# A change to a kernel

A Trainium2 kernel in Tile. Each change is traced through the code before it is run; then its result is given, and at the end why.

## The inputs

From the reference program:

~~~python
D_MODEL = 1024
BATCH = 1
SEQ = 1024
DEPTH = 1
D_MIX = D_MODEL
HEAD_DIM = 64
D_ATTN = D_MIX // 2
N_Q_HEADS = D_ATTN // HEAD_DIM
N_KV_HEADS = 2
Q_PER_KV = N_Q_HEADS // N_KV_HEADS
WINDOW = 128
BLOCK = WINDOW
D_SSM = D_MIX - D_ATTN
SSM_GROUP = 16
N_SSM_GROUPS = D_SSM // SSM_GROUP
STATE = 64
D_KV = N_KV_HEADS * HEAD_DIM
D_IN = D_ATTN + 2 * D_KV + D_SSM
D_FF = ((8 * D_MODEL // 3 + 127) // 128) * 128
N_MOD = 9
EPS = 1e-6
kernel_name = "hybrid_swa_sinks_s5_macaron_sandwich_adaln"
~~~

The reference program's inputs, by name, type and shape:

~~~text
x: float32 [1, 1024, 1024]
c: float32 [1, 1024]
w_ada: float32 [1, 1024, 9216]
b_ada: float32 [1, 9216]
g_pre_ff1: float32 [1, 1024]
g_post_ff1: float32 [1, 1024]
w1_gate: float32 [1, 1024, 2816]
w1_up: float32 [1, 1024, 2816]
w1_down: float32 [1, 2816, 1024]
g_pre_mix: float32 [1, 1024]
g_post_mix: float32 [1, 1024]
w_in: float32 [1, 1024, 1280]
attn_sinks: float32 [1, 8]
ssm_a_re: float32 [1, 32, 64]
ssm_a_im: float32 [1, 32, 64]
ssm_log_step: float32 [1, 32]
ssm_b_re: float32 [1, 32, 64, 16]
ssm_b_im: float32 [1, 32, 64, 16]
ssm_c_re: float32 [1, 32, 16, 64]
ssm_c_im: float32 [1, 32, 16, 64]
ssm_d: float32 [1, 512]
ssm_w_glu: float32 [1, 512, 512]
ssm_b_glu: float32 [1, 512]
g_attn_out: float32 [1, 512]
g_ssm_out: float32 [1, 512]
w_out: float32 [1, 1024, 1024]
g_pre_ff2: float32 [1, 1024]
g_post_ff2: float32 [1, 1024]
w2_gate: float32 [1, 1024, 2816]
w2_up: float32 [1, 1024, 2816]
w2_down: float32 [1, 2816, 1024]
~~~

## The kernel

This version passes the check below. Parts that the changes do not touch are left out, as marked.

~~~python
from contextlib import ExitStack
import numpy as np
import concourse.bass as bass
import concourse.tile as tile
from concourse import mybir
from concourse.masks import make_identity
from concourse._compat import with_exitstack
F32 = mybir.dt.float32
F32R = mybir.dt.float32r
I32 = mybir.dt.int32
AF = mybir.ActivationFunctionType
ALU = mybir.AluOpType
MUL, ADD, SUB, MAX, MIN = ALU.mult, ALU.add, ALU.subtract, ALU.max, ALU.min
P = 128
D = 1024
NK = 8
NT = 8
FF = 2816
NF = FF // P
EPS = 1e-6
NH = 8
BIG = 12582912.0
NEG = -1.0e30
@with_exitstack
def tile_layer(ctx: ExitStack, tc: tile.TileContext, a: dict, out: bass.AP, stage: str = "all"):
    nc = tc.nc
    pe, act, dve, pool, sp = nc.tensor, nc.scalar, nc.vector, nc.gpsimd, nc.sync
    cp = ctx.enter_context(tc.tile_pool(name="consts", bufs=1))
    sb = ctx.enter_context(tc.tile_pool(name="slots", bufs=1))
    sm = ctx.enter_context(tc.tile_pool(name="small", bufs=4))
    ps = ctx.enter_context(tc.tile_pool(name="banks", bufs=1, space=bass.MemoryType.PSUM))
    dr = ctx.enter_context(tc.tile_pool(name="dram", bufs=1, space=bass.MemoryType.DRAM))
    uid = [0]
    def slot(tag, shape, dt=F32):
        uid[0] += 1
        return sb.tile([P] + list(shape), dt, tag=tag, name=f"{tag}_{uid[0]}")
    def bank(tag, shape=(512,)):
        uid[0] += 1
        return ps.tile([P] + list(shape), F32, tag=tag, name=f"{tag}_{uid[0]}")
    def small(n, name):
        uid[0] += 1
        return sm.tile([P, n], F32, tag=f"s_{name}_{n}", name=f"s{uid[0]}")
    class Rot:
        def __init__(self, *tags):
            self.tags, self.i = tags, 0
        def __call__(self):
            t = self.tags[self.i % len(self.tags)]
            self.i += 1
            return t
    def names(c, *idx):
        return tuple(f"{c}{i}" for i in idx)
    def split(hi, lo, src):
        act.copy(hi, src)
        dve.tensor_tensor(lo, src, hi.bitcast(F32), op=SUB)
    def mm3(psum, wh, wl, xh, xl, first, last):
        pe.matmul(psum, wh, xh, start=first, stop=False)
        pe.matmul(psum, wh, xl, start=False, stop=False)
        pe.matmul(psum, wl, xh, start=False, stop=last)
    tr_rot = Rot("b6", "b7")
    o_rot = Rot(*names("h", *range(8)))
    ident = cp.tile([P, P], F32, name="ident")
    make_identity(nc, ident)
    ones = cp.tile([P, 2], F32, name="ones")
    pool.memset(ones, 1.0)
    cols = cp.tile([P, 136], F32, name="cols")
    modc = cp.tile([P, 72], F32, name="modc")
    gsc = cp.tile([P, 3, 8], F32, name="gsc")
    ggc = cp.tile([P, 3, 8], F32, name="ggc")
    r8 = cp.tile([P, 16], F32, name="r8")
    rstd_a, rstd_s, ss_a = (cp.tile([P, 8], F32, name=x) for x in ("rstd_a", "rstd_s", "ss_a"))
    sink = cp.tile([P, NH], F32, name="sink")
    crow = slot("c0", [D])
    sp.dma_start(crow, a["c"].partition_broadcast(P))
    act.activation(crow, crow, AF.Silu)
# ... lines 75 to 78 left out
    x_d = [a["x"], dr.tile([NT, P, D], F32, name="x1_d"), dr.tile([NT, P, D], F32, name="x2_d"), out]
    row_d = dr.tile([3, D], F32, name="row_d")
    e_d = dr.tile([4, P, 4, 2, P], F32, name="e_d")
    f_d = dr.tile([4, P, 2, 4, P], F32, name="f_d")
    tw_d = dr.tile([4, P, 2, 512], F32, name="tw_d")
    kp_d = dr.tile([512, 240], F32, name="kp_d")
    g_ds = [dr.tile([NF // 2, 7, P, 512], F32, name=f"g_d{i}") for i in range(2)]
    def rsqrt(v, n):
        s, y = small(n, "rss"), small(n, "rsy")
        act.activation(s, v, AF.Sqrt)
        dve.reciprocal(y, s)
        dve.scalar_tensor_tensor(s, y, -0.5, y, op0=MUL, op1=MUL)
        dve.tensor_tensor(s, s, v, op=MUL)
        dve.scalar_tensor_tensor(y, s, 1.5, y, op0=ADD, op1=MUL)
        return y
    def rstd_of(ss, n, count):
        v = small(n, "rsv")
        dve.tensor_scalar(v, ss, 1.0 / count, EPS, op0=MUL, op1=ADD)
        return rsqrt(v, n)
    def row_rstd(src, junk):
        ss = small(1, "ss")
        act.activation(junk, src, AF.Square, accum_out=ss)
        return rstd_of(ss, 1, D)
    def ada_load(j, tag):
        w = slot(tag, [D])
        sp.dma_start(w, a["w_ada"][j])
        return w
    def ada_block(j, w):
        return dve.tensor_tensor_reduce(w, w, crow, 1.0, b_ada[:, j : j + 1], MUL, ADD, modc[:, j : j + 1])
    def ada_late(j, w):
        pool.tensor_tensor(w, w, crow, op=MUL)
        return lambda: act.activation(w, w, AF.Identity, accum_out=modc[:, j : j + 1])
    def mod(v):
        return modc[:, 8 * v : 8 * v + 8]
    def gate_row(n, v, half):
        g = ggc[:, n, :]
        if half:
            dve.scalar_tensor_tensor(g, mod(v), 0.5, gains[:, 2 * n + 1, :], op0=MUL, op1=MUL)
        else:
            dve.tensor_tensor(g, mod(v), gains[:, 2 * n + 1, :], op=MUL)
        pool.dma_start(row_d[n].rearrange("(k p) -> p k", p=P), g)
    def scale_cols(n, v, ks=slice(0, 8)):
        dve.scalar_tensor_tensor(gsc[:, n, ks], mod(v)[:, ks], 1.0, gains[:, 2 * n, ks], op0=ADD, op1=MUL)
    def load_row(n, tag):
        r = slot(tag, [D])
        sp.dma_start(r, row_d[n].partition_broadcast(P))
        return r
    def turned(xs, b):
        pt = bank(tr_rot(), [4, P])
        for kk in range(4):
            k = 4 * b + kk
            pe.transpose(pt[:, kk, :], xs[:, k * P : (k + 1) * P], ident)
        return pt
    def to_hf(t, xs, hf, *ns):
        for b, n in enumerate(ns):
            pt = turned(xs, b)
            for kk in range(4):
                k = 4 * b + kk
                dst = hf[k][:, t * P : (t + 1) * P]
                if n is None and b == 0:
                    act.copy(dst, pt[:, kk, :])
                elif n is None:
                    dve.tensor_copy(dst, pt[:, kk, :])
                elif b == 0:
                    act.activation(
                        dst, pt[:, kk, :], AF.Identity, scale=gsc[:, n, k : k + 1], bias=mod(3 * n)[:, k : k + 1]
                    )
                else:
                    dve.tensor_scalar(
                        dst, pt[:, kk, :], gsc[:, n, k : k + 1], mod(3 * n)[:, k : k + 1], op0=MUL, op1=ADD
                    )
    def by_j(x, c, n):
        return x.rearrange("p (j c) -> p j c", j=8)[:, :, c : c + n]
    def to_mix(t, xs, stage, b, i):
        pt = turned(xs, b)
        for kk in range(4):
            k = 4 * b + kk
            dst, src = by_j(stage[k], 16 * i, 16), pt[:, kk, :].rearrange("p (j l) -> p j l", j=8)
            scale, shift = gsc[:, 1, k : k + 1], mod(3)[:, k : k + 1]
            if b == 0:
                act.activation(dst, src, AF.Identity, scale=scale, bias=shift)
            else:
                dve.tensor_scalar(dst, src, scale, shift, op0=MUL, op1=ADD)
    def split_mix(ts, stage, hm, ks):
        for k in ks:
            split(*(by_j(x[k], 16 * ts[0], 16 * len(ts)) for x in hm), by_j(stage[k], 0, 16 * len(ts)))
    def epilogue(n, t, f, grow, x_tag, j_tag, g_tag, normed, eng=dve):
        xt, junk, g = slot(x_tag, [D]), slot(j_tag, [D]), slot(g_tag, [D])
        sp.dma_start(xt, x_d[n][t])
        r = row_rstd(f, junk)
        eng.tensor_tensor(g, f, grow, op=MUL)
        dve.scalar_tensor_tensor(xt, g, r[:, 0:1], xt, op0=MUL, op1=ADD)
        sp.dma_start(x_d[n + 1][t], xt)
        if normed:
            r = row_rstd(xt, f)
            act.activation(f, xt, AF.Identity, scale=r[:, 0:1])
    def epilogue_half(n, t, f, grow, x_tag, j_tag, g_tag, normed):
        xt, junk, g = slot(x_tag, [D]), slot(j_tag, [D]), slot(g_tag, [D])
        sp.dma_start(xt, x_d[n][t])
        halves = slice(0, 512), slice(512, D)
        ss = small(2, "ssh")
        lo, hi = halves
        act.activation(junk[:, hi], f[:, hi], AF.Square, accum_out=ss[:, 1:2])
        pool.tensor_tensor(g[:, hi], f[:, hi], grow[:, hi], op=MUL)
        dve.tensor_scalar(ss[:, 1:2], ss[:, 1:2], 1.0 / D, EPS, op0=MUL, op1=ADD)
        def finish():
            act.activation(junk[:, lo], f[:, lo], AF.Square, accum_out=ss[:, 0:1])
            dve.tensor_tensor(g[:, lo], f[:, lo], grow[:, lo], op=MUL)
            v = small(1, "ssv")
            dve.scalar_tensor_tensor(v, ss[:, 0:1], 1.0 / D, ss[:, 1:2], op0=MUL, op1=ADD)
            r = rsqrt(v, 1)
            if normed:
                dve.scalar_tensor_tensor(xt, g, r[:, 0:1], xt, op0=MUL, op1=ADD)
                sp.dma_start(x_d[n + 1][t], xt)
                r = row_rstd(xt, f)
                act.activation(f, xt, AF.Identity, scale=r[:, 0:1])
            else:
                for h, eng in zip(halves, (sp, act)):
                    dve.scalar_tensor_tensor(xt[:, h], g[:, h], r[:, 0:1], xt[:, h], op0=MUL, op1=ADD)
                    eng.dma_start(x_d[n + 1][t][:, h], xt[:, h])
        return finish
    class Weights:
        ORDER = ("1", "6", "2", "5", "7", "3", "4")
        def __init__(self, w, first_tags):
            self.w = w
            self.first_tags = first_tags
            self.seq = [(u, m) for u in range(2, NF) for m in self.ORDER]
            self.raw, self.state, self.ops, self.n = {}, {}, {}, 0
            self.r_rot = Rot(*names("r", 0, 1, 2, 3))
            self.w_rot = Rot(*names("w", 0, 1, 2, 3))
            self.t_rot = Rot("t0", "t1")
        def load(self, u, c):
            if u >= NF or (u, c) in self.raw:
                return
            r = slot(self.r_rot(), [2, 512])
            sp.dma_start(r, self.w[u // 2, u % 2, c])
            self.raw[u, c] = r
            self.state.setdefault(u, {})
        def first(self, c):
            for u in range(2):
                self.load(u, c)
                for f in range(2):
                    op = slot(self.w_rot() if c == 0 else self.first_tags[2 * u + f], [2, 512], F32R)
                    split(op[:, 0], op[:, 1], self.raw[u, c][:, f])
                    self.ops[u, f, c] = op
        def conv(self, upto):
            while self.n < min(upto, len(self.seq)):
                u, m = self.seq[self.n]
                for i in range(2):
                    self.load(u, i)
                r0, r1, st = self.raw[u, 0], self.raw[u, 1], self.state[u]
                b11, b12, b21, b22 = r0[:, 0], r0[:, 1], r1[:, 0], r1[:, 1]
                if m == "6":
                    dve.tensor_tensor(b11, b12, b11, op=SUB)
                    st["t2"] = slot(self.t_rot(), [512])
                    dve.tensor_tensor(st["t2"], b22, b11, op=SUB)
                if m == "7":
                    dve.tensor_tensor(b12, b22, b12, op=SUB)
                if m == "4":
                    dve.tensor_tensor(st["t2"], b21, st["t2"], op=SUB)
                src = {"1": b11, "6": st.get("t2"), "2": b21, "5": b11, "7": b12, "3": b22, "4": st.get("t2")}[m]
                op = slot(self.w_rot(), [2, 512], F32R)
                split(op[:, 0], op[:, 1], src)
                self.ops[u, m] = op
                self.n += 1
                if m == "4":
                    for i in range(2):
                        self.load(u + 2, i)
    A_OF = {"1": "a11", "2": "a12", "3": "s4", "4": "a22", "5": "s1", "6": "s2", "7": "s3"}
    class GateUp:
        def __init__(self, n, wt, hf, slots, eng):
            self.g_d, self.wt, self.hf, self.slots, self.eng = g_ds[n // 2], wt, hf, slots, eng
            self.pb_rot = Rot(*names("b", 0, 1, 2, 3, 4, 5))
            self.A, self.pb, self.st = {}, {}, {}
        def q(self, r, c, k):
            return self.hf[4 * c + k][:, 512 * r : 512 * r + 512]
        def put(self, name, k, src):
            o = slot(self.slots[name][k], [2, 512], F32R)
            split(o[:, 0], o[:, 1], src)
            self.A.setdefault(name, []).append(o)
        def block(self, r, c, k):
            self.put(f"a{r + 1}{c + 1}", k, self.q(r, c, k))
        def s12(self):
            q = self.q
            for k in range(4):
                dve.tensor_tensor(q(1, 1, k), q(1, 0, k), q(1, 1, k), op=ADD)
                self.put("s1", k, q(1, 1, k))
                pool.tensor_tensor(q(1, 0, k), q(0, 0, k), q(1, 0, k), op=SUB)
            for k in range(4):
                dve.tensor_tensor(q(1, 1, k), q(1, 1, k), q(0, 0, k), op=SUB)
                self.put("s2", k, q(1, 1, k))
                pool.tensor_tensor(q(0, 1, k), q(0, 1, k), q(1, 1, k), op=SUB)
        def s34(self):
            for k in range(4):
                self.put("s3", k, self.q(1, 0, k))
            for k in range(4):
                self.put("s4", k, self.q(0, 1, k))
        def first(self, r, c, between=None):
            for k in range(4):
                x = self.A[f"a{r + 1}{c + 1}"][k]
                for u in range(2):
                    for f in range(2):
                        if c == 0 and k == 0:
                            self.pb[r, u, f] = bank(f"b{4 * r + 2 * u + f}")
                        w = self.wt.ops[u, f, c][:, :, k * P : (k + 1) * P]
                        mm3(self.pb[r, u, f], w[:, 0], w[:, 1], x[:, 0], x[:, 1], c == 0 and k == 0, c == 1 and k == 3)
                if between:
                    between(k)
        def first_done(self, r):
            for f in range(2):
                s = slot(o_rot(), [512])
                act.activation(s, self.pb[r, 0, f], AF.Silu)
                dve.tensor_tensor(s, s, self.pb[r, 1, f], op=MUL)
                self.result(0, r, f, s)
            if r == 1:
                self.sums(0, [slot(o_rot(), [512]) for _ in range(4)])
        def result(self, pair, r, f, s):
            self.st[r, f] = s
            if (r, f) != (1, 0):
                sp.dma_start(self.g_d[pair, {(0, 0): 0, (0, 1): 1, (1, 1): 3}[r, f]], s)
        def sums(self, pair, dst):
            a11, a12, a21, a22 = (self.st[i] for i in ((0, 0), (0, 1), (1, 0), (1, 1)))
            s1, s2, s3, s4 = dst
            for m, d, x, y, op in ((7, s3, a11, a21, SUB), (5, s1, a21, a22, ADD), (6, s2, s1, a11, SUB), (3, s4, a12, s2, SUB)):
                self.eng.tensor_tensor(d, x, y, op=op)
                sp.dma_start(self.g_d[pair, m - 1], d)
        def rest(self, hook):
            U = {}
            wt = self.wt
            def step(u, m):
                op, x = wt.ops.pop((u, m)), self.A[A_OF[m]]
                st = U.setdefault(u, {})
                pb = bank(self.pb_rot())
                for k in range(4):
                    wk = op[:, :, k * P : (k + 1) * P]
                    mm3(pb, wk[:, 0], wk[:, 1], x[k][:, 0], x[k][:, 1], k == 0, k == 3)
                def done(r, f, src):
                    if u % 2 == 0:
                        act.activation(src, src, AF.Silu)
                        st[r, f] = src
                    else:
                        s = U[u - 1][r, f]
                        dve.tensor_tensor(s, s, src, op=MUL)
                        self.result(u // 2, r, f, s)
                def new(key):
                    st[key] = slot(o_rot(), [512])
                    return st[key]
                def add(dst, x):
                    dve.tensor_tensor(dst, x, pb, op=ADD)
                    return dst
# ... lines 329 to 350 left out
    NH_F = NF // 2
    PRODUCTS = ("1", "2", "5", "6", "3", "7")
    def down(n, wd, then, hook, last):
        g_d = g_ds[n // 2]
        ns = len(PRODUCTS) * NH_F
        L, R, raw, ops, late_ops, last_raw, last_ops = {}, {}, {}, {}, {}, {}, {}
# ... lines 357 to 362 left out
        def upto(key, n_, most, f):
            while state[key] < min(n_, most):
                f(state[key])
                state[key] += 1
        def load(s):
            m, i = PRODUCTS[s // NH_F], s % NH_F
            g = slot(raw_rots[0 if s < 4 else 1 if m != "7" else 2](), [512])
            sp.dma_start(g, g_d[i, int(m) - 1])
            raw[s] = g
            if m in "12":
                if m == "1":
                    L[i] = slot(f"a{i}", [2, 512])
                tc.keep_in_program_order(sp.dma_start(L[i][:, int(m) - 1], wd[i, int(m) - 1, :, 0]))
            elif m in "56":
                if m == "5":
                    R[i] = slot(f"a{16 + i}", [2, 512])
                tc.keep_in_program_order(sp.dma_start(R[i][:, int(m) - 5], wd[i, int(m) - 5, :, 1]))
        def sums(s):
            m, i = PRODUCTS[s // NH_F], s % NH_F
            if m == "5":
                pool.tensor_tensor(L[i][:, 0], R[i][:, 0], L[i][:, 0], op=SUB)
            elif m == "6":
                pool.tensor_tensor(L[i][:, 0], R[i][:, 1], L[i][:, 0], op=SUB)
            elif m == "3":
                pool.tensor_tensor(L[i][:, 1], L[i][:, 1], L[i][:, 0], op=SUB)
            elif m == "7":
                pool.tensor_tensor(R[i][:, 0], R[i][:, 1], R[i][:, 0], op=SUB)
        def conv(s):
            m, i = PRODUCTS[s // NH_F], s % NH_F
            upto("load", s + 1, ns, load)
            upto("sum", s + 3, min(ns, state["load"]), sums)
            src = {"1": L[i][:, 0], "2": L[i][:, 1], "5": L[i][:, 0], "6": L[i][:, 0]}.get(m)
            if src is None:
                src = R[i][:, "73".index(m)]
            g = raw.pop(s)
            x, w = slot(a_rot(), [2, 512], F32R), slot(w_rot(), [2, 512], F32R)
            split(x[:, 0], x[:, 1], g)
            split(w[:, 0], w[:, 1], src)
            ops[s] = (x, w)
            upto("load", s + 7 if s > 3 else s + 5, ns, load)
        def last_load(s):
            t, c, nc_ = pieces[s]
            g = slot(piece_rot(), [nc_, P])
            sp.dma_start(g, g_d[c : c + nc_, 3, :, t * P : (t + 1) * P].rearrange("i p t -> p i t"))
            last_raw[s] = g
        def last_conv(s):
            upto("lload", s + 1, len(pieces), last_load)
            g = last_raw.pop(s)
            x = slot(last_rot(), [2, pieces[s][2], P], F32R)
            split(x[:, 0], x[:, 1], g)
            last_ops[s] = x
            upto("lload", s + 3, len(pieces), last_load)
        f = [None] * NT
        lo, hi = slice(0, 512), slice(512, D)
# ... lines 417 to 462 left out
        for s, (t, c, nc_) in enumerate(pieces):
            upto("lconv", s + 3, len(pieces), last_conv)
            x = last_ops.pop(s)
            if c == 0:
                pb = bank(pb_rot())
                y = f[4 + t]
                tags = (f"q{t % 2}", "w3" if t < 2 else "q2", ("r0", "r2", "r3", "q3")[t])
                finish = epilogue_half(n, 4 + t, y, grow, *tags, then is not None)
            for i in range(nc_):
                w = late_ops[c + i]
                mm3(pb, x[:, 0, i], x[:, 1, i], w[:, 0], w[:, 1], c + i == 0, c + i == NH_F - 1)
            if c + nc_ == NH_F:
                dve.tensor_tensor(y[:, lo], y[:, lo], pb, op=ADD)
                finish()
                if then is not None:
                    todo.extend(then(f, 4 + t))
            if todo:
                todo.pop(0)()
# ... lines 481 to 483 left out
    AT = (1, 1, 0, 1, 0, 1, 0, 1, 0, 1, 0, 1)
    mb = Rot(*names("b", *range(8)))
    class Stream:
        def __init__(self, items, r_rot, ahead):
            self.items, self.r_rot, self.ahead = items, r_rot, ahead
            self.raw, self.ready, self.i = {}, {}, 0
        def load(self, upto):
            while self.i < min(upto, len(self.items)):
                ap, shape = self.items[self.i][:2]
                r = slot(self.r_rot(), shape)
                sp.dma_start(r, ap)
                self.raw[self.i] = r
                self.i += 1
        def conv(self, i):
            if i >= len(self.items) or i in self.ready:
                return
            self.load(i + 1)
            ap, shape, th, tl, *gain = self.items[i]
            hi, lo = slot(th, shape, F32R), slot(tl, shape, F32R)
            r = self.raw.pop(i)
            if gain:
                act.activation(hi, r, AF.Identity, scale=gain[0])
                dve.scalar_tensor_tensor(lo, r, gain[0], hi.bitcast(F32), op0=MUL, op1=SUB)
            else:
                split(hi, lo, r)
            self.ready[i] = (hi, lo)
            self.load(i + 1 + self.ahead)
        def get(self, i):
            self.conv(i)
            return self.ready.pop(i)
    QKV = (0, 2, 1, 3, 4, 5)
    def mix_streams():
        sets = [("w2", "w3"), ("w0", "w1"), ("q4", "q3"), ("q0", "q1"), ("q2", "q5"), ("q6", "q7")]
        ins = [(a["w_qkv"][i], [NK, P], *sets[j]) for j, i in enumerate(QKV)]
        us = [(a["w_u"][i], [2, 512], f"q{2 * i}", f"q{2 * i + 1}") for i in range(4)]
        outs = [("a24", "a25"), ("a26", "a27"), ("w0", "w1"), ("w2", "w3")]
        outs2 = outs[:2] + [("a0", "a1"), ("a2", "a3")]
        late = [(a["w_out"][i], [D], *outs[i], g_attn[:, i : i + 1]) for i in range(4)]
        late += [(a["w_glu"][i], [4, P], f"h{4 + 2 * (i % 2)}", f"h{5 + 2 * (i % 2)}") for i in range(4)]
        shares = [(a["w_out"][4 + i], [D], *outs2[i], g_ssm[:, i : i + 1]) for i in range(4)]
        return Stream(ins, Rot(*names("r", 2, 3, 0, 1)), 3), Stream(us, Rot("w2", "w3"), 1), Stream(late, Rot("a14", "a15", "a14", "a15", "r0", "c0", "r0", "c0"), 1), Stream(shares, Rot(*names("w", 0, 1, 2, 3)), 3)
    def mix(hm, st, st_u, late, shares, todo, start):
        def hk(k, lo):
            return hm[lo][k]
        kT, vT = slot("a16", [D]), slot("a17", [D])
        qT = [slot(f"a{18 + m}", [D]) for m in range(4)]
        v_hi, v_lo = slot("a22", [NT, P], F32R), slot("a23", [NT, P], F32R)
        dsts = [kT, vT] + qT
        wq = {}
        def project(i, hf):
            wh, wl = wq[i]
            pb = bank(mb(), [8, 64])
            for k in range(NK):
                xh, xl = (hk(k, lo).rearrange("p (j c) -> p j c", j=8)[:, :, 64 * hf : 64 * hf + 64] for lo in range(2))
                mm3(pb, wh[:, k, :], wl[:, k, :], xh, xl, k == 0, k == NK - 1)
            blocks = dsts[i][:, 512 * hf : 512 * hf + 512].rearrange("p (t j l) -> p t j l", t=4, j=8)
            act.mul(blocks, pb.rearrange("p j (t l) -> p t j l", t=4), 0.125 if i >= 2 else 1.0)
            if i == 1:
                pt = bank(mb(), [4, P])
                for k in range(4):
                    t = 4 * hf + k
                    pe.transpose(pt[:, k, :], vT[:, t * P : (t + 1) * P], ident)
                split(v_hi[:, 4 * hf : 4 * hf + 4, :], v_lo[:, 4 * hf : 4 * hf + 4, :], pt)
        for j, i in enumerate(QKV):
            wq[i] = st.get(j)
            st.conv(j + 1)
            project(i, 0)
            if todo and j < 2:
                for f in todo[: 4 if j == 0 else None]:
                    f()
                todo = todo[4:]
# ... lines 555 to 560 left out
        A = {}
        def at_scores(t):
            nk = 1 if t == 0 else 2
            p2 = [slot(x, [2, 2, 256]) for x in (("a26", "a27"), ("a17", "c0"))[t % 2]]
            pr = {4 * kv + m: p2[m // 2][:, kv, m % 2] for kv in range(2) for m in range(4)}
            mx = small(8, "mx")
            ks = slice((2 - nk) * P, 256)
            for mp in range(2):
                pb = [bank(mb(), [2, 256]) for _ in range(2)]
                for m in (2 * mp, 2 * mp + 1):
                    for kv in range(2):
                        rows = slice(64 * kv, 64 * kv + 64)
                        pe.matmul(
                            pb[kv][:, m % 2, ks],
                            qT[m][rows, t * P : (t + 1) * P],
                            kT[rows, (t + 1 - nk) * P : (t + 1) * P],
                            start=True,
                            stop=True,
                        )
# ... lines 580 to 597 left out
        def at_turn(t):
            nk = 1 if t == 0 else 2
            pr = A.pop(t)
            A[t] = {}
            for kv in range(2):
                for b in range(2 - nk, 2):
                    pt = bank(mb(), [4, P])
                    for m in range(4):
                        pe.transpose(pt[:, m, :], pr[4 * kv + m][:, b * P : (b + 1) * P], ident)
                    A[t][kv, b] = ph, pl = slot(o_rot(), [512], F32R), slot(o_rot(), [512], F32R)
                    split(ph, pl, pt.rearrange("p m q -> p (m q)"))
# ... lines 609 to 627 left out
        def ss_load(q):
            e = slot(f"q{q % 2}", [4, 2, P])
            tw = slot(f"q{2 + q % 2}", [2, 512])
            f = slot(f"q{4 + q % 2}", [2, 4, P])
            tt = slot(f"q{6 + q % 2}", [8, P])
            sp.dma_start(e, e_d[q])
            sp.dma_start(tw, tw_d[q])
            for j in range(8):
                src = kp_d[q * P : (q + 1) * P, 112 - 16 * j : 240 - 16 * j].rearrange("(g h) w -> h g w", g=8)
                sp.dma_start(tt[16 * j : 16 * j + 16], src)
            sp.dma_start(f, f_d[q])
            B[q] = dict(e=e, tw=tw, f=f, t=tt)
        def at(n):
            if 3 <= n < NT + 3:
                at_values(n - 3)
            if 2 <= n < NT + 2:
                at_turn(n - 2)
            if n < NT:
                at_scores(n)
        wu, un = [], []
        def project_u(j):
            pb = bank(mb())
            for k in range(NK):
                hh, hl = (hk(k, lo)[:, j * P : (j + 1) * P] for lo in range(2))
                wh, wl = (w[:, k % 2, :] for w in wu[k // 2])
                pe.matmul(pb, hh, wh, start=k == 0, stop=False)
                pe.matmul(pb, hh, wl, start=False, stop=False)
                pe.matmul(pb, hl, wh, start=False, stop=k == NK - 1)
            for q in range(4):
                act.copy(un[q][:, :, j, :], pb[:, q * P : (q + 1) * P].rearrange("p (g h) -> p g h", g=8))
# ... lines 658 to 673 left out
        B = {}
# ... lines 675 to 689 left out
        W = [slot(t, [2, 512]) for t in names("a", 4, 5, 6)]
# ... lines 691 to 714 left out
            def v3(x):
                return x.rearrange("p (g c) -> p g c", g=4)[:, :, 0 : P - 1]
# ... lines 717 to 745 left out
        def y_split(q):
            y_hl[q] = tuple(slot(t, [D], F32R) for t in names("q", *((0, 2), (4, 6), (1, 3), (5, 7))[q]))
            split(*y_hl[q], y_t[q])
        acc = []
        def out_a(t):
            acc.append(slot(("r1", "r2", "r3", "a14", "a15", "a4", "a5", "a6")[t], [D]))
            tk = slice(t * P, (t + 1) * P)
            for dh in range(2):
                dk = slice(dh * 512, dh * 512 + 512)
                pb = bank(mb())
                for m in range(4):
                    mm3(pb, mix_a[0][m][:, tk], mix_a[1][m][:, tk], wo[m][0][:, dk], wo[m][1][:, dk], m == 0, m == 3)
                dve.tensor_scalar(acc[t][:, dk], pb, rstd_a[:, t : t + 1], None, op0=MUL)
        wo, mix_a = [], []
        def more(n):
            if n < NT + 3:
                at(n)
            if n == NT + 2:
                late.load(1)
                dve.tensor_copy(rstd_a, rstd_of(ss_a, 8, 512))
                mix_a.extend([slot(f"a{16 + 4 * i + m}", [D], F32R) for m in range(4)] for i in range(2))
                for m in range(4):
                    split(mix_a[0][m], mix_a[1][m], ag[m])
                wo.extend(late.get(i) for i in range(4))
            return n + 1
        ss_load(1)
# ... lines 772 to 782 left out
        ss_load(3)
        while n < NT + 3:
            n = more(n)
        ss_state(3)
# ... lines 787 to 789 left out
        y_split(0)
        y_split(1)
        out_a(2)
        out_a(3)
        ss_out(3)
        for t in range(4, 8):
            out_a(t)
        y_split(2)
        y_split(3)
        shares.load(4)
        late.conv(4)
        late.conv(5)
        if stage == "ypre":
            for q in range(4):
                sp.dma_start(out[q], y_t[q])
            return None
        mix_s = [[slot(f"a{16 + 2 * m + i}", [D], F32R) for i in range(2)] for m in range(4)]
        sqs = slot("a7", [D])
        y_rot, s_rot = Rot("t0", "t1", "h0", "h1"), Rot("h2", "h3")
        for m in range(4):
            gh, gl = late.get(4 + m)
            for hf in range(2):
                tk = slice(hf * 512, hf * 512 + 512)
                pb = bank(mb())
                for k in range(4):
                    mm3(pb, gh[:, k, :], gl[:, k, :], y_hl[k][0][:, tk], y_hl[k][1][:, tk], k == 0, k == 3)
                y2 = slot(y_rot(), [512])
                act.activation(y2, pb, AF.Sigmoid, bias=b_glu[:, m : m + 1])
                dve.tensor_tensor(y2, y2, y_t[m][:, tk], op=MUL)
                split(mix_s[m][0][:, tk], mix_s[m][1][:, tk], y2)
                if m == 0:
                    act.activation(sqs[:, tk], y2, AF.Square)
                else:
                    s2 = slot(s_rot(), [512])
                    act.activation(s2, y2, AF.Square)
                    pool.tensor_tensor(sqs[:, tk], sqs[:, tk], s2, op=ADD)
            if m < 2:
                late.conv(6 + m)
            shares.conv(m)
        wo = [shares.get(i) for i in range(4)]
        grow = load_row(1, "a12")
        hf = [slot(f"q{k}", [D]) for k in range(NK)]
        g2 = start(hf)
        wt = g2.wt
        x_rot = Rot("a10", "a11")
        def turn(t):
            to_hf(t, acc[t], hf, 2, 2)
        for t in range(NT):
            tk = slice(t * P, (t + 1) * P)
            pbs = [bank(f"b{(2 * t + dh) % 6}") for dh in range(2)]
            for dh, pb in enumerate(pbs):
                dk = slice(dh * 512, dh * 512 + 512)
                for m in range(4):
                    mm3(pb, mix_s[m][0][:, tk], mix_s[m][1][:, tk], wo[m][0][:, dk], wo[m][1][:, dk], m == 0, m == 3)
            if t == 0:
                pc = bank(tr_rot(), [8])
                for i in range(NT):
                    pe.matmul(pc[:, i : i + 1], sqs[:, i * P : (i + 1) * P], ones[:, 0:1], start=True, stop=True)
                dve.tensor_copy(rstd_s, rstd_of(pc, 8, 512))
            for dh, pb in enumerate(pbs):
                dk = slice(dh * 512, dh * 512 + 512)
                dve.scalar_tensor_tensor(acc[t][:, dk], pb, rstd_s[:, t : t + 1], acc[t][:, dk], op0=MUL, op1=ADD)
            epilogue(1, t, acc[t], grow, x_rot(), "a13", ("c0", "a8")[t % 2], True, pool)
            if t >= 3:
                turn(t - 3)
            if t == 3:
                for u in range(2):
                    wt.load(u, 0)
            if t == 5:
                for u in range(2):
                    wt.load(u, 1)
                wt.first(0)
            if t >= 6:
                for k in range(3) if t == 6 else (3,):
                    g2.block(0, 0, k)
        if stage == "mix":
            return None
        g2.first(0, 0, lambda k: turn({0: 5, 2: 6}[k]) if k % 2 == 0 else None)
        for k in range(4):
            g2.block(0, 1, k)
        wt.first(1)
        g2.first(0, 1, lambda k: turn(7) if k == 1 else None)
        for k in range(4):
            g2.block(1, 0, k)
        g2.first(1, 0)
        for k in range(4):
            g2.block(1, 1, k)
        return g2
    def prep_steps():
        spr = ctx.enter_context(tc.tile_pool(name="ssm", bufs=1))
        V = {}
        def T(name, shape=(16,)):
            if name not in V:
                V[name] = spr.tile([P] + list(shape), F32, name=name)
            return V[name]
# ... lines 885 to 995 left out
        def cmul(dr_, di_, ar, ai, br, bi, tm, neg):
            pool.tensor_tensor(dr_, ar, br, op=MUL)
            pool.tensor_tensor(tm, ai, bi, op=MUL)
            pool.tensor_tensor(dr_, dr_, tm, op=SUB)
            pool.tensor_tensor(di_, ar, bi, op=MUL)
            pool.tensor_tensor(tm, ai, br, op=MUL)
            pool.tensor_tensor(di_, di_, tm, op=ADD)
            if neg:
                dve.tensor_scalar(di_, di_, -1.0, None, op0=MUL)
        def step_e(q):
            gs = slice(4 * q, 4 * q + 4)
            G = {}
            def compute():
                G["g"] = gr, gi = [slot(t, [4, 8, 16]) for t in ("q3", "q4")]
                tm = slot("q5", [4, 8, 16])
                sh = [P, 4, 8, 16]
                rv, bb = V["rv"], V["bb"]
                pr, pi = (rv[:, i, gs, :].unsqueeze(3).broadcast_to(sh) for i in range(2))
                br, bi = (bb[:, i, gs, :].unsqueeze(2).broadcast_to(sh) for i in range(2))
                cmul(gr, gi, pr, pi, br, bi, tm, False)
            def products():
                et = slot("c0", [4, 2, P])
                for ri, g in enumerate(G["g"]):
                    pt = bank(tr_rot(), [4, P])
                    for k in range(4):
                        pe.transpose(pt[:, k, :], g[:, k].rearrange("p j h -> p (j h)"), ident)
                    act.copy(et[:, :, ri, :], pt)
                pool.dma_start(e_d[q], et)
            return compute, products
        def step_f(q):
            gs = slice(4 * q, 4 * q + 4)
            G = {}
            def compute():
# ... lines 1029 to 1037 left out
                if q == 0:
                    pool.memset(bd, 0.0)
                    z = slot("c0", [4, 112])
                    pool.memset(z, 0.0)
                    pool.dma_start(kp_d.rearrange("(p g) w -> p g w", g=4)[:, :, 0:112], z)
                for gp in range(2):
                    pool.tensor_copy(bd[64 * gp : 64 * gp + 64, :, :, gp, :], bb[64 * gp : 64 * gp + 64, :, gs, :])
                for ri, f in enumerate((fr, fi)):
                    pool.dma_start(f_d[q, :, ri].rearrange("p g (k h) -> p g k h", k=8), f[:, :, 1:9, :])
            def products():
                bd = V["bd"]
                pk = bank(tr_rot(), [P])
                for g in range(4):
                    for ri, f in enumerate(G["f"]):
                        pe.matmul(
                            pk[32 * g : 32 * g + 32, :],
                            bd[:, ri, g].rearrange("p a h -> p (a h)"),
# ... lines 1055 to 1057 left out
                        )
                ks = slot("c0", [P])
                act.copy(ks, pk)
                dve.scalar_tensor_tensor(ks[:, 0:16], V["delta"], d_col[:, q : q + 1], ks[:, 0:16], op0=MUL, op1=ADD)
                pool.dma_start(kp_d[q * P : (q + 1) * P, 112:240], ks)
            return compute, products
        def step_tw(q):
            gs = slice(4 * q, 4 * q + 4)
            sh = [P, 4, P]
            ang, n, t = (slot(x, [4, P]) for x in ("q3", "q4", "q5"))
# ... lines 1068 to 1074 left out
                if i == 0:
                    dve.tensor_tensor(ang, ang, t, op=ADD)
            dve.scalar_tensor_tensor(n, ang, -1.0, ang, op0=MUL, op1=MIN)
            tw = slot("c0", [2, 4, P])
            act.activation(tw[:, 0], n, AF.Sin, bias=V["hpi"][:, 0:1], scale=6.283185)
            act.activation(tw[:, 1], ang, AF.Sin, scale=6.283185)
            pool.dma_start(tw_d[q], tw.rearrange("p r g c -> p r (g c)"))
        def two(f, q):
            f(q)
            f(q + 1)
        steps = [step_base, lambda: two(step_tw, 0), lambda: two(step_tw, 2)]
        parts = [f(q) for q in range(4) for f in (step_e, step_f)]
        steps.append(parts[0][0])
        for i in range(1, 8):
            steps.append(lambda i=i: (parts[i - 1][1](), parts[i][0]()))
        steps.append(parts[7][1])
        return steps
    hf = [slot(f"q{k}", [D]) for k in range(NK)]
    w1 = Weights(a["w1_gu"], names("a", 4, 5, 6, 7))
    g1 = GateUp(0, w1, hf, {
        "a11": names("a", 16, 17, 18, 19), "a12": names("a", 20, 21, 22, 23), "s1": names("a", 24, 25, 26, 27),
        "s2": names("a", 0, 1, 2, 3), "s3": names("a", 4, 5, 6, 7), "a21": names("a", 8, 9, 10, 11),
        "s4": names("a", 8, 9, 10, 11), "a22": names("a", 12, 13, 14, 15)}, dve)
    ada_rot = Rot(*names("a", 8, 9, 10, 11, 12, 13, 14, 15, 20, 21, 22, 23, 12, 13, 14, 15))
    def load_in_order(tag, src, shape=(D,)):
        w = slot(tag, shape)
        tc.keep_in_program_order(sp.dma_start(w, src))
        return w
    def x_in(xi, junk):
        r = row_rstd(xi, slot(junk, [D]))
        act.activation(xi, xi, AF.Identity, scale=r[:, 0:1])
        return xi
    def ada_in(k, ws):
        ada_block(8 + k, ws[0])
        ada_late(k, ws[1])()
        dve.tensor_tensor(modc[:, k : k + 1], modc[:, k : k + 1], b_ada[:, k : k + 1], op=ADD)
        scale_cols(0, 1, slice(k, k + 1))
    def modulate(r, k):
        x = g1.q(r, k // 4, k % 4)
        dve.tensor_scalar(x, x, gsc[:, 0, k : k + 1], mod(0)[:, k : k + 1], op0=MUL, op1=ADD)
    def loads(c):
        xs = [load_in_order(f"a{4 * c + t}", x_d[0][4 * c + t]) for t in range(4)]
        ada = []
        for k in range(4 * c, 4 * c + 4):
            if k % 4 == 3:
                for u in range(2):
                    w1.load(u, c)
            ada.append([load_in_order(ada_rot(), a["w_ada"][j]) for j in (8 + k, k)])
        return xs, ada
    xs, ada = loads(0)
    for t in range(4):
        with tc.high_priority():
            to_hf(t, x_in(xs[t], f"a{24 + t}"), hf, None, None)
    for k in range(4):
        ada_in(k, ada[k])
        modulate(0, k)
        g1.block(0, 0, k)
    w1.first(0)
    g1.first(0, 0)
    xs, ada = loads(1)
    for t in range(4):
        to_hf(4 + t, x_in(xs[t], f"a{24 + t}"), hf, 0, None)
    for k in range(4):
        g1.block(1, 0, k)
    g1.first(1, 0)
    for k in range(4, 8):
        ada_in(k, ada[k - 4])
        for r in range(2):
            modulate(r, k)
            g1.block(r, 1, k - 4)
    w1.first(1)
    g1.first(0, 1)
    sp.dma_start(sink, a["sinks"].partition_broadcast(P))
    def second_half(g):
        for i in range(2):
            g.wt.load(2, i)
        g.first_done(0)
        g.wt.conv(3)
        g.s12()
        g.first(1, 1)
        g.first_done(1)
        g.s34()
# ... lines 1157 to 1160 left out
    def hook1(i):
        if i >= 4 and i % 3 and (ada_rest or ada_raw or ada_open):
# ... lines 1163 to 1169 left out
            if ada_raw:
                j, w = ada_raw.pop(0)
                if i % 3 == 1:
                    ada_open.append(ada_late(j, w))
                    by_pool.append(j)
                else:
                    tc.keep_in_program_order(ada_block(j, w))
            if not (ada_raw or ada_open):
                for j in by_pool:
                    dve.tensor_tensor(modc[:, j : j + 1], modc[:, j : j + 1], b_ada[:, j : j + 1], op=ADD)
                gate_row(0, 2, True)
                scale_cols(1, 4)
                gate_row(1, 5, False)
                scale_cols(2, 7)
                gate_row(2, 8, True)
                prep.extend(prep_steps())
        elif prep and i % 5 == 3:
            prep.pop(0)()
    def hook2(i):
        while prep and (i % 2 or i == NH_F - 1):
            prep.pop(0)()
            if i < NH_F - 1:
                break
    g1.rest(hook1)
    ins, us, late, shares = mix_streams()
    hm = [[], []]
    stages = {}
    def to_mix_(f, t):
        if t == 0:
            for lo in range(2):
                hm[lo].extend(slot(f"a{8 * lo + k}", [D], F32R) for k in range(NK))
        ts = [t for t in {0: (0, 1, 2, 3), 4: (4, 5), 5: (4, 5)}.get(t, (t,))]
        stage = stages.setdefault(ts[0], [])
        def steps(t, b):
            if not stage and len(ts) > 1:
                stage.extend(slot(f"h{k}", [P * len(ts)]) for k in range(NK))
            elif not stage:
                for i in range(2):
                    x = slot(f"t{i}" if t == 6 else f"h{i}", [4, P])
                    stage.extend(x[:, k] for k in range(4))
            to_mix(t, f[t], stage, b, t - ts[0])
        todo = [lambda t=t, b=b: steps(t, b) for t in (ts if t == 0 else [t]) for b in range(2)]
        if t != 4:
            todo += [lambda ks=ks: split_mix(ts, stage, hm, ks) for ks in (range(0, 4), range(4, 8))]
        return todo
    def before_mix():
        ins.load(3)
        ins.conv(0)
    def dump(n):
        for t in range(NT):
            xt = slot("q0", [D])
            sp.dma_start(xt, x_d[n][t])
            sp.dma_start(out[t], xt)
    todo = down(0, a["w1_d"], to_mix_, hook2, before_mix)
    if stage == "ffn1":
        return dump(1)
    def start(hf):
        return GateUp(2, Weights(a["w2_gu"], names("a", 16, 17, 18, 19)), hf, {
            "a11": names("a", 7, 9, 14, 15), "a12": names("a", 20, 21, 22, 23), "a21": names("a", 24, 25, 26, 27),
            "s4": names("a", 24, 25, 26, 27), "a22": names("a", 10, 11, 12, 13), "s1": names("a", 8, 4, 5, 6),
            "s2": names("a", 0, 1, 2, 3), "s3": names("a", 16, 17, 18, 19)}, pool)
    g2 = mix(hm, ins, us, late, shares, todo, start)
    if stage in ("u", "ypre"):
        return
    if stage == "mix":
        return dump(2)
    second_half(g2)
    g2.rest(lambda i: None)
    down(2, a["w2_d"], None, lambda i: None, lambda: None)
def _cols(v, n):
    return np.asarray(v, dtype=np.float32).reshape(n, P).T
def layout(i):
    g = {k: np.asarray(v) for k, v in i.items()}
    c = np.ascontiguousarray
    o = {}
    o["x"] = c(g["x"][0].reshape(NT, 16, 8, D).transpose(0, 2, 1, 3).reshape(NT, P, D))
    o["c"] = c(g["c"][0])
    o["w_ada"] = c(g["w_ada"][0].T.reshape(72, P, D))
# ... lines 1248 to 1260 left out
    o["w_u"] = c(w[:, 768:].reshape(4, 2, P, 512).transpose(0, 2, 1, 3))
    wo = g["w_out"][0]
    o["w_out"] = c(np.concatenate([wo[:512][heads], wo[512:]]).reshape(8, P, D))
    o["w_glu"] = c(g["ssm_w_glu"][0].reshape(4, P, 4, P).transpose(2, 1, 0, 3))
    o["sinks"] = c(g["attn_sinks"][0])
    def states(v):
        return v.reshape((16, P) + v.shape[2:]).swapaxes(0, 1)
# ... lines 1268 to 1272 left out
    o["k_delta"] = c(np.tile(np.eye(16, dtype=np.float32), (8, 1)))
# ... lines 1274 to 1280 left out
def unlayout(y):
    return np.ascontiguousarray(y.reshape(NT, 8, 16, D).transpose(0, 2, 1, 3)).reshape(1, NT * P, D)
_OUT = (NT, P, D)
def kernel(**inputs):
# ... lines 1285 to 1288 left out
    for name, v in layout(inputs).items():
        arrays[f"in_{name}"] = v
        aps[name] = nc.dram_tensor(f"in_{name}", v.shape, mybir.dt.from_np(v.dtype), kind="ExternalInput").ap()
    out = nc.dram_tensor("out_x", _OUT, F32, kind="ExternalOutput").ap()
# ... lines 1293 to 1297 left out
~~~

## The check

Each version is built for the chip and then run in the instruction-level simulator with its race detector on. The run must end, and the outputs must be finite and agree with the reference within bounds. A version can fail by a data race, a semaphore race, a deadlock, NaN or inf, wrong values, a read of memory that it has not written, or a refusal by the build. The simulator fills memory that was never written with NaN and refuses most reads of bytes that still belong to an earlier tile. Tile gives a tile its slot at its first write; tiles of one tag take their slots in the order in which the code first writes them, while other ready work may be reordered; a deadlock over slots is found when the kernel is built. The race detector takes semaphore waits and drains, with what follows from them, as order. Queue order serves between TensorE's matmuls and transposes, except in the row-tile case below; on another engine it does not order a compute instruction's write after an earlier compute instruction's read, whatever the distance. It also counts as data races, when nothing orders them, two engines on one PSUM bank and 32-partition quadrant, reads included; two matmuls from different row tiles of one tiling mode into one bank and quadrant; and two Pool instructions in which different Q7 cores both read or both write the same 16 partitions, the cores being counted from each operand's start partition. A wait on an engine's compute instruction covers its earlier compute instructions. Most reads of SBUF or PSUM bytes last written under another tensor's name are refused, padding included.

## Change 1, to the kernel above

~~~diff
--- before.py
+++ after.py
@@ -49,9 +49,9 @@
             return t
     def names(c, *idx):
         return tuple(f"{c}{i}" for i in idx)
-    def split(hi, lo, src):
+    def split(hi, lo, src, eng=dve):
         act.copy(hi, src)
-        dve.tensor_tensor(lo, src, hi.bitcast(F32), op=SUB)
+        eng.tensor_tensor(lo, src, hi.bitcast(F32), op=SUB)
     def mm3(psum, wh, wl, xh, xl, first, last):
         pe.matmul(psum, wh, xh, start=first, stop=False)
         pe.matmul(psum, wh, xl, start=False, stop=False)
@@ -199,9 +199,8 @@
         return finish
     class Weights:
         ORDER = ("1", "6", "2", "5", "7", "3", "4")
-        def __init__(self, w, first_tags):
-            self.w = w
-            self.first_tags = first_tags
+        def __init__(self, w, first_tags, eng):
+            self.w, self.first_tags, self.eng = w, first_tags, eng
             self.seq = [(u, m) for u in range(2, NF) for m in self.ORDER]
             self.raw, self.state, self.ops, self.n = {}, {}, {}, 0
             self.r_rot = Rot(*names("r", 0, 1, 2, 3))
@@ -219,7 +218,7 @@
                 self.load(u, c)
                 for f in range(2):
                     op = slot(self.w_rot() if c == 0 else self.first_tags[2 * u + f], [2, 512], F32R)
-                    split(op[:, 0], op[:, 1], self.raw[u, c][:, f])
+                    split(op[:, 0], op[:, 1], self.raw[u, c][:, f], self.eng if c == 0 else dve)
                     self.ops[u, f, c] = op
         def conv(self, upto):
             while self.n < min(upto, len(self.seq)):
@@ -254,7 +253,7 @@
             return self.hf[4 * c + k][:, 512 * r : 512 * r + 512]
         def put(self, name, k, src):
             o = slot(self.slots[name][k], [2, 512], F32R)
-            split(o[:, 0], o[:, 1], src)
+            split(o[:, 0], o[:, 1], src, self.eng if name == "a12" and k % 2 else dve)
             self.A.setdefault(name, []).append(o)
         def block(self, r, c, k):
             self.put(f"a{r + 1}{c + 1}", k, self.q(r, c, k))
@@ -519,7 +518,7 @@
         outs = [("a24", "a25"), ("a26", "a27"), ("w0", "w1"), ("w2", "w3")]
         outs2 = outs[:2] + [("a0", "a1"), ("a2", "a3")]
         late = [(a["w_out"][i], [D], *outs[i], g_attn[:, i : i + 1]) for i in range(4)]
-        late += [(a["w_glu"][i], [4, P], f"h{4 + 2 * (i % 2)}", f"h{5 + 2 * (i % 2)}") for i in range(4)]
+        late += [(a["w_glu"][i], [4, P], f"h{2 * i}", f"h{2 * i + 1}") for i in range(4)]
         shares = [(a["w_out"][4 + i], [D], *outs2[i], g_ssm[:, i : i + 1]) for i in range(4)]
         return Stream(ins, Rot(*names("r", 2, 3, 0, 1)), 3), Stream(us, Rot("w2", "w3"), 1), Stream(late, Rot("a14", "a15", "a14", "a15", "r0", "c0", "r0", "c0"), 1), Stream(shares, Rot(*names("w", 0, 1, 2, 3)), 3)
     def mix(hm, st, st_u, late, shares, todo, start):
@@ -805,11 +804,14 @@
             return None
         mix_s = [[slot(f"a{16 + 2 * m + i}", [D], F32R) for i in range(2)] for m in range(4)]
         sqs = slot("a7", [D])
-        y_rot, s_rot = Rot("t0", "t1", "h0", "h1"), Rot("h2", "h3")
-        for m in range(4):
-            gh, gl = late.get(4 + m)
-            for hf in range(2):
-                tk = slice(hf * 512, hf * 512 + 512)
+        y_rot = Rot("t0", "t1")
+        glu, wo = [], []
+        def gate(hf):
+            tk = slice(hf * 512, hf * 512 + 512)
+            for m in range(4):
+                if hf == 0:
+                    glu.append(late.get(4 + m))
+                gh, gl = glu[m]
                 pb = bank(mb())
                 for k in range(4):
                     mm3(pb, gh[:, k, :], gl[:, k, :], y_hl[k][0][:, tk], y_hl[k][1][:, tk], k == 0, k == 3)
@@ -820,48 +822,54 @@
                 if m == 0:
                     act.activation(sqs[:, tk], y2, AF.Square)
                 else:
-                    s2 = slot(s_rot(), [512])
+                    s2 = slot("a8", [512])
                     act.activation(s2, y2, AF.Square)
                     pool.tensor_tensor(sqs[:, tk], sqs[:, tk], s2, op=ADD)
-            if m < 2:
-                late.conv(6 + m)
-            shares.conv(m)
-        wo = [shares.get(i) for i in range(4)]
-        grow = load_row(1, "a12")
+                if hf == 0:
+                    if m < 2:
+                        late.conv(6 + m)
+                    shares.conv(m)
+        def share(t):
+            tk = slice(t * P, (t + 1) * P)
+            pbs = [bank(f"b{(2 * t + dh) % 6}") for dh in range(2)]
+            for m in range(4):
+                for dh, pb in enumerate(pbs):
+                    dk = slice(dh * 512, dh * 512 + 512)
+                    mm3(pb, mix_s[m][0][:, tk], mix_s[m][1][:, tk], wo[m][0][:, dk], wo[m][1][:, dk], m == 0, m == 3)
+            if t % 4 == 0:
+                pc = bank(tr_rot(), [4])
+                for i in range(4):
+                    pe.matmul(pc[:, i : i + 1], sqs[:, (t + i) * P : (t + i + 1) * P], ones[:, 0:1], start=True, stop=True)
+                dve.tensor_copy(rstd_s[:, t : t + 4], rstd_of(pc, 4, 512))
+            for dh, pb in enumerate(pbs):
+                dk = slice(dh * 512, dh * 512 + 512)
+                dve.scalar_tensor_tensor(acc[t][:, dk], pb, rstd_s[:, t : t + 1], acc[t][:, dk], op0=MUL, op1=ADD)
+            tags = (f"w{t % 2}", "w2", ("c0", "w3")[t % 2]) if t < 4 else (f"a{10 + t % 2}", "a13", ("c0", "a8")[t % 2])
+            epilogue(1, t, acc[t], grow, *tags, True, pool)
+        def turn(t):
+            to_hf(t, acc[t], hf, 2, 2)
+        gate(0)
+        wo.extend(shares.get(i) for i in range(4))
+        grow = load_row(1, "a9")
+        for t in range(4):
+            share(t)
+        gate(1)
         hf = [slot(f"q{k}", [D]) for k in range(NK)]
         g2 = start(hf)
         wt = g2.wt
-        x_rot = Rot("a10", "a11")
-        def turn(t):
-            to_hf(t, acc[t], hf, 2, 2)
-        for t in range(NT):
-            tk = slice(t * P, (t + 1) * P)
-            pbs = [bank(f"b{(2 * t + dh) % 6}") for dh in range(2)]
-            for dh, pb in enumerate(pbs):
-                dk = slice(dh * 512, dh * 512 + 512)
-                for m in range(4):
-                    mm3(pb, mix_s[m][0][:, tk], mix_s[m][1][:, tk], wo[m][0][:, dk], wo[m][1][:, dk], m == 0, m == 3)
-            if t == 0:
-                pc = bank(tr_rot(), [8])
-                for i in range(NT):
-                    pe.matmul(pc[:, i : i + 1], sqs[:, i * P : (i + 1) * P], ones[:, 0:1], start=True, stop=True)
-                dve.tensor_copy(rstd_s, rstd_of(pc, 8, 512))
-            for dh, pb in enumerate(pbs):
-                dk = slice(dh * 512, dh * 512 + 512)
-                dve.scalar_tensor_tensor(acc[t][:, dk], pb, rstd_s[:, t : t + 1], acc[t][:, dk], op0=MUL, op1=ADD)
-            epilogue(1, t, acc[t], grow, x_rot(), "a13", ("c0", "a8")[t % 2], True, pool)
-            if t >= 3:
-                turn(t - 3)
-            if t == 3:
+        for t in range(4, NT):
+            share(t)
+            if t < 6:
+                turn(2 * t - 8)
+                turn(2 * t - 7)
                 for u in range(2):
-                    wt.load(u, 0)
+                    wt.load(u, t - 4)
             if t == 5:
-                for u in range(2):
-                    wt.load(u, 1)
                 wt.first(0)
             if t >= 6:
                 for k in range(3) if t == 6 else (3,):
                     g2.block(0, 0, k)
+        turn(4)
         if stage == "mix":
             return None
         g2.first(0, 0, lambda k: turn({0: 5, 2: 6}[k]) if k % 2 == 0 else None)
@@ -1090,7 +1098,7 @@
         steps.append(parts[7][1])
         return steps
     hf = [slot(f"q{k}", [D]) for k in range(NK)]
-    w1 = Weights(a["w1_gu"], names("a", 4, 5, 6, 7))
+    w1 = Weights(a["w1_gu"], names("a", 4, 5, 6, 7), dve)
     g1 = GateUp(0, w1, hf, {
         "a11": names("a", 16, 17, 18, 19), "a12": names("a", 20, 21, 22, 23), "s1": names("a", 24, 25, 26, 27),
         "s2": names("a", 0, 1, 2, 3), "s3": names("a", 4, 5, 6, 7), "a21": names("a", 8, 9, 10, 11),
@@ -1224,7 +1232,7 @@
     if stage == "ffn1":
         return dump(1)
     def start(hf):
-        return GateUp(2, Weights(a["w2_gu"], names("a", 16, 17, 18, 19)), hf, {
+        return GateUp(2, Weights(a["w2_gu"], names("a", 16, 17, 18, 19), pool), hf, {
             "a11": names("a", 7, 9, 14, 15), "a12": names("a", 20, 21, 22, 23), "a21": names("a", 24, 25, 26, 27),
             "s4": names("a", 24, 25, 26, 27), "a22": names("a", 10, 11, 12, 13), "s1": names("a", 8, 4, 5, 6),
             "s2": names("a", 0, 1, 2, 3), "s3": names("a", 16, 17, 18, 19)}, pool)
~~~

### Trace

1. Hunks in order.
- `split` gains `eng=dve` for the subtraction.
- `Weights.__init__` takes `eng`; `first` passes `self.eng` when `c == 0`.
- `GateUp.put` passes `self.eng` for `a12` with odd `k`.
- The `w_glu` operands move from h4..h7 used twice to h0..h7 used once.
- The gating loop becomes `gate(hf)`: `y_rot` is t0,t1, the square goes to a8, and the `glu` list holds four operand pairs.
- `share(t)` swaps the m/dh nesting, makes `pc` `[4]` at t=0 and t=4, and uses tags w0/w1, w2, c0/w3 for t<4.
- `grow` moves from a12 to a9. Four shares run between `gate(0)` and `gate(1)`. Turns and weight loads move, with `turn(4)` after the loop.
- The two `Weights` calls pass `dve` and `pool`.

2. Names and signatures. Both constructor calls pass three arguments. `GateUp.eng` is set in its constructor before any `put`. The new `glu, wo = [], []` rebinds the `wo` that `out_a` and `more` read, but their last calls (`out_a(7)`, `more` in the while loop) precede it. `turn` reads `hf`, bound before the first `turn` at t=4, and `gate`'s own `hf` parameter is local to it. `grow` is bound before `share(0)`. These names resolve.

3. Is the Pool subtraction legal? In `first`, `lo` is `op[:, 1]`, `src` is `raw[u, 0][:, f]` and `hi` is `op[:, 0]`, all in SBUF slots. In `put`, `src` is `hf[4+k][:, 0:512]`, also SBUF. The PSUM source in `mix` (`split(v_hi..., pt)`) keeps the default `dve`. The PSUM page of the Trainium skill bars GpSimd only from PSUM operands. All operands start at partition 0 and span 128, so each core keeps its own 16 partitions. ACT's write of `hi` is a tracked dependency. The Trainium skill does not say anything on a Pool output of dtype float32r; fp32 Pool arithmetic on such tiles gives the same difference.

4. The glu operands. `late.conv(4)` writes h0,h1 and `late.conv(5)` writes h2,h3. In `gate(0)`, m=0 gets item 4 and runs `late.conv(6)` into h4,h5; m=1 gets 5 and runs `late.conv(7)` into h6,h7; m=2 and m=3 get 6 and 7. Does y or the square still want h0..h3? The new `y_rot` is t0,t1 only and the square uses a8, so no. Raw tags are r0,c0,r0,c0: item 6 follows item 4's release, item 7 follows item 5's. `gate(1)` reads `glu[m]` with no second `get`. The next `o_rot` use in printed code is in `first_done`, after `gate(1)`.

5. Halves of `mix_s` and `sqs`. `gate(0)` writes columns 0..511 of each and `share(0..3)` reads columns 0..511. `gate(1)` writes 512..1023; `share(4)` reads from 512. For `sqs`, t=0 reads i=0..3 as columns 0..511, and t=4 reads (4+i)*128 = 512..1023. `rstd_s[:, 0:4]` and `[:, 4:8]` are written before their readers. Nothing unwritten is read.

6. PSUM. `share` alternates two banks inside m: t=0 uses b0,b1; t=3 b0,b1; t=4 b2,b3; t=7 b2,b3. Each bank's group has `m == 0` as first and `m == 3` as last, so interleaving does not clear another's bits: the zero region is one bank. The four `pc` matmuls are single, start=True, disjoint columns, so nothing accumulates across them. `gate(1)` takes four `mb` banks after `share(3)`, each freed by its readers.

7. w tags for t<4. `shares.load(4)` put raws in w0..w3. `gate(0)` runs `shares.conv(0..3)`, which releases each. Epilogue 0: xt w0, junk w2, g c0; epilogue 1: w1, w2, w3; epilogues 2 and 3 repeat. c0's glu raw (item 7) was released by `late.conv(7)`. At t=5 `wt.first(0)` takes w0..w3 after epilogue 3. Each tile is 1024 floats, as the tags already hold.

8. r tags. acc[0..2] are r1,r2,r3. At t=4 `turn(0)`, `turn(1)` read acc[0], acc[1]; then loads (0,0), (1,0) take r0,r1. At t=5 `turn(2)`, `turn(3)` run; loads (0,1), (1,1) take r2,r3. Every earlier holder has its last read ahead in the code.

9. q tags. `y_hl` occupies q0..q7 until `gate(1)`; new `hf` tiles are first written by `turn(0)` in iteration t=4. `turn` covers 0,1,2,3 before t=6, then 4, then 5, 6, 7. `block(0, 0, k)` reads columns 0..511, complete after `turn(3)`.

10. a9. `grow` sits in a9 and epilogue 7 reads it. But slots["a11"] is a7,a9,a14,a15, and `block(0, 0, 1)` is issued at t=6. Does this make a cycle? The new a9 tile waits for `grow`'s release, which needs epilogue 7's Pool multiply, which needs acc[7], `share(7)`'s matmuls and mix_s. None reads the a11 operand; the first reader is `g2.first(0, 0, ...)`, after the loop. Other ready work may go ahead, so the write merely moves past epilogue 7's multiply. A delay, not a cycle.

11. a15. acc[4] is in a15, read by `turn(4)`, now after `block(0, 0, 3)`, which wants a15. `turn(4)` needs acc[4], a b6/b7 bank and hf columns 512..639. The bank's latest holders before it are turns 0..3 and `pc`; the hf columns are disjoint from the block's. No edge leads from the a15 operand to `turn(4)`, so again only a wait. a14 (acc[3]) is released by `turn(3)`, and a7 (`sqs`) by `pc` at t=4.

12. a8 and a9 during the gates. The tags of `y_t`, live until `gate(1)`, are in left-out lines. Printed evidence: epilogues for t<4 avoid a10..a13, and old code first touched a8 only after all gates. If `y_t` held a8, `s2` at hf=0 m=1 could block t1 and deadlock. Nothing printed shows that placement, so this remains the unseen part. Within the gate, `s2` is released by each Pool add, and g in a8 at t=5 comes after the last.

13. Space. Small tags of width 4 are added (rsv, rss, rsy, four buffers each of 16 bytes before padding): a few hundred bytes. Pool "ssm" is partly left out, so the total cannot be formed.

14. Weighing. No printed line gives a fault. The riskiest new accesses are the a9 and a15 operands written ahead, in code, of `grow`'s and acc[4]'s last reads; both close because neither epilogue 7 nor `turn(4)` depends on an a11 operand, whose first reader is `g2.first(0, 0, ...)`. The remaining doubts are deadlock through a8/a9 held by unseen tiles, and the Pool float32r output. The forecast is that the version will pass.

Verdict before the run: it passes the check (chance of passing: 77 in 100).

### Result

The version passed the check.

## Why change 1 passed

A near version read memory that it had not written, or went out of bounds:

~~~text
RuntimeError: Attempt to read data for sbuf tensor q0_1637_9268 (id: 1285) accessed memory that's potentially conflicting with
  - q0_1495_8569 (line 36, id: 1176)
~~~

From that version to this one:

~~~diff
--- before.py
+++ after.py
@@ -870,4 +870,5 @@
                 for k in range(3) if t == 6 else (3,):
                     g2.block(0, 0, k)
+        turn(4)
         if stage == "mix":
             return None
~~~

The easiest thing to lose was full coverage of the new `hf` tiles. The old loop ran `turn(t - 3)` for t=3..7, giving turns 0 to 4, and the callbacks of `g2.first` added 5, 6 and 7. The new loop runs `turn(2 * t - 8)` and `turn(2 * t - 7)` only for t=4 and 5, giving 0 to 3. The callbacks are unchanged, so the single `turn(4)` after the loop is the only line that fills columns 512..639 in all eight `hf` tiles before they are read (`s12` later overwrites them in place).

The near version lacks exactly that line. Its message names a read of a `q0` tile, `q0_1637_9268`, that meets bytes of `q0_1495_8569`. Likely the first is `hf[0]` and the second the `y_hl[0]` high part that `y_split(0)` put in q0. The likely reader is `g2.block(1, 0, k)` at k=0, whose `q(1, 0, k)` spans columns 512..1023. The deciding rule comes from the check: most reads of bytes last written under another tensor's name are refused.

Placing `turn(4)` after `block(0, 0, 3)` is sound: the block reads columns 0..511, and its wait for a15 runs from `turn(4)` to the block's write, with no edge back. On a chip the near version would likely use stale values in place of the fifth token tile (not run).

The trace in hindsight. Step 9 decided it by listing turns 0 to 7, though it did not name the reader of columns 512..639; step 11 showed that the late `turn(4)` makes no cycle.

Step 10 is false in "the first reader is `g2.first(0, 0, ...)`": the subtraction in `split` reads `hi.bitcast(F32)` first. Neither `turn(4)` nor epilogue 7 reads anything from it, so the conclusion stands. Step 14 repeats the same claim.

Step 12 is false in "old code first touched a8 only after all gates": `hm[1][0]` and the first GateUp's `s4` and `a21` tiles used a8 earlier.

Step 3 speaks of "The PSUM source in `mix`", but `split(ph, pl, pt.rearrange(...))` is a second one, also on the default engine.

Step 12 rested on left-out lines for `y_t`. The pass settles that doubt about deadlock, and the builder's acceptance of the Pool float32r output; the second is not settled for a chip.

To carry over. When a loop that fills column slices of a tile is re-indexed or split, list every index that the loop, its callbacks and the lines after it cover, and match the list against the first read of each column range.
